# A change to a kernel

A Trainium2 kernel in Tile. Each change is traced through the code before it is run; then its result is given, and at the end why.

## The inputs

From the reference program:

~~~python
D_MODEL = 1024
BATCH = 1
SEQ = 2048
DEPTH = 1
CHUNK = 64
RWKV_HEADS = 16
RWKV_HEAD_DIM = 64
RWKV_WIDTH = RWKV_HEADS * RWKV_HEAD_DIM
DECAY_LORA = 64
ICLR_LORA = 64
S5_GROUPS = 32
S5_GROUP_DIM = 16
S5_WIDTH = S5_GROUPS * S5_GROUP_DIM
S5_STATE = 64
SHIFT_WIDTH = 3 * RWKV_WIDTH + DECAY_LORA + ICLR_LORA
IN_WIDTH = SHIFT_WIDTH + RWKV_WIDTH + 2 * S5_WIDTH + 2 * D_MODEL
SPLIT_POINTS = (SHIFT_WIDTH,
                SHIFT_WIDTH + RWKV_WIDTH,
                SHIFT_WIDTH + RWKV_WIDTH + S5_WIDTH,
                SHIFT_WIDTH + RWKV_WIDTH + 2 * S5_WIDTH,
                SHIFT_WIDTH + RWKV_WIDTH + 2 * S5_WIDTH + D_MODEL)
RWKV_SPLITS = (RWKV_WIDTH, 2 * RWKV_WIDTH, 3 * RWKV_WIDTH, 3 * RWKV_WIDTH + DECAY_LORA)
RMS_EPS = 1e-6
LNX_EPS = 64e-5
DT_MIN = 1e-3
DT_MAX = 1e-1
kernel_name = 'rwkv7_s5_gated_hybrid_block'
_first_inputs = setup_inputs
_narrow_inputs = setup_inputs
~~~

The reference program's inputs, by name, type and shape:

~~~text
x: float32 [1, 2048, 1024]
norm_g: float32 [1, 1024]
w_in: float32 [1, 1024, 7296]
mu_shift: float32 [1, 3200]
w0: float32 [1, 1024]
w_up: float32 [1, 64, 1024]
a0: float32 [1, 1024]
a_up: float32 [1, 64, 1024]
k_k: float32 [1, 1024]
k_a: float32 [1, 1024]
r_k: float32 [1, 16, 64]
lnx_g: float32 [1, 1024]
lnx_b: float32 [1, 1024]
lam_re: float32 [1, 32, 64]
lam_im: float32 [1, 32, 64]
log_dt: float32 [1, 32]
b_re: float32 [1, 32, 64, 16]
b_im: float32 [1, 32, 64, 16]
c_re: float32 [1, 32, 16, 64]
c_im: float32 [1, 32, 16, 64]
d_skip: float32 [1, 32, 16]
w_glu: float32 [1, 512, 1024]
b_glu: float32 [1, 1024]
p_a: float32 [1, 1024, 1024]
p_b: float32 [1, 512, 1024]
w_out: float32 [1, 1024, 1024]
final_g: float32 [1024]
~~~

## The kernel

This version passes the check below. Parts that the changes do not touch are left out, as marked.

~~~python
import math
from itertools import chain
from contextlib import ExitStack
import concourse.bass as bass
import concourse.tile as tile
from concourse import mybir
from concourse._compat import with_exitstack
from concourse.masks import make_identity
F32 = mybir.dt.float32
F32R = mybir.dt.float32r
AF = mybir.ActivationFunctionType
ALU = mybir.AluOpType
PSUM = bass.MemoryType.PSUM
DRAM = bass.MemoryType.DRAM
P = 128
T = 2048
D = 1024
NP = 8
TB = 512
NTB = T // TB
C = 64
NC = TB // C
G = 32
GB = 4
SC = 8
NCH = T // SC
EH = math.exp(-0.5)
MAGIC = 12582912.0
RATE = 7.0
SKIP = ()
SOLVE = 6
GAP = 4
LAG = 4
KEEP = 1
SG0 = 2
SG1 = 24
NE0 = 2
ALT = 2
LAG2 = 5
YJ = 28
P1 = 13
P2 = 21
TAIL = 1.3
# ... lines 44 to 46 left out
class Woven:
    def __init__(self, eng):
        self.eng, self.chain, self.due = eng, iter(()), 0
    def step(self):
        if self.due and next(self.chain, 0) == 0:
            self.due = 0
        self.due = max(self.due - 1, 0)
    def catch_up(self, left=0):
        while self.due > left:
            self.step()
    def __getattr__(self, name):
        f = getattr(self.eng, name)
        def call(*a, **kw):
            r = f(*a, **kw)
            self.step()
            return r
        return call
# ... lines 64 to 95 left out
):
# ... lines 97 to 103 left out
    const = ctx.enter_context(tc.tile_pool(name="const", bufs=1))
    wp = ctx.enter_context(tc.tile_pool(name="wp", bufs=2))
    psg = ctx.enter_context(tc.tile_pool(name="psg", bufs=2, space=PSUM))
    psm = ctx.enter_context(tc.tile_pool(name="psm", bufs=3, space=PSUM))
    dram = ctx.enter_context(tc.tile_pool(name="dram", bufs=1, space=DRAM))
    def dtile(name, shape):
        return dram.tile(shape, F32, tag=name, name=name)
# ... lines 111 to 118 left out
    def ctile(name, shape, dt=F32):
        return const.tile(shape, dt, tag=name, name=name)
# ... lines 121 to 123 left out
    ones = wp.tile([P, 4, P], F32, tag="raw", name="ones")[:, 0, :]
# ... lines 125 to 147 left out
    def params():
        prows = wp.tile([P, 4, P], F32, tag="raw", name="prows")[0:101, 0, :]
# ... lines 150 to 157 left out
        pps = psm.tile([P, 512], F32, tag="m", name="pps")
# ... lines 159 to 168 left out
    def mu(i):
        return prm[:, i:i + 1]
    def omm(i):
        return pd[:, i:i + 1]
    def col(base, i, tl=None):
        tl = prm if tl is None else tl
        return tl[:, base + i:base + i + 1]
    def dma_w(src, nk, name, alt=False):
        raws = []
        for a in range(0, nk, 4):
            if a and alt:
                raw = hp.tile([P, 4, P], F32, tag="xa", name=f"raw_{name}_{a}")
            else:
                raw = wp.tile([P, 4, P], F32, tag="raw", name=f"raw_{name}_{a}")
            pool.dma_start(out=raw, in_=src[a * P:(a + 4) * P, :].rearrange("(k p) c -> p k c", p=P))
            raws.append(raw)
        return raws
    rest_ = []
    def split_later(hi, lo, src):
        act.copy(hi, src)
        rest_.append(lambda: dve.tensor_tensor(out=lo, in0=src, in1=hi.bitcast(F32), op=ALU.subtract))
    def split_w(raw, name, later=False):
        hi = wp.tile([P, 4, P], F32R, tag="whi", bufs=3, name=f"whi_{name}")
        lo = wp.tile([P, 4, P], F32R, tag="wlo", bufs=3, name=f"wlo_{name}")
        (split_later if later else split)(hi, lo, raw)
        return hi, lo
    def load_w(src, nk, name):
        return [split_w(raw, f"{name}_{i}") for i, raw in enumerate(dma_w(src, nk, name))]
    def gemm_g(ps, w, xs, nk, n=2):
        xhi, xlo = xs
        for k in range(nk):
            hi, lo = w[k // 4]
            pe.matmul(ps, hi[:, k % 4, :], xhi[:, k, :], start=(k == 0), stop=False)
            pe.matmul(ps, hi[:, k % 4, :], xlo[:, k, :], start=False, stop=False)
            pe.matmul(ps, lo[:, k % 4, :], xhi[:, k, :], start=False, stop=(k == nk - 1))
            if k % n == n - 1:
                yield 3 * n
    def gemm(ps, w, xs, nk):
        for _ in gemm_g(ps, w, xs, nk):
            pass
    def split(hi, lo, src, scale=None):
        if scale is None:
            act.copy(hi, src)
            dve.tensor_tensor(out=lo, in0=src, in1=hi.bitcast(F32), op=ALU.subtract)
        else:
            act.activation(out=hi, in_=src, func=AF.Copy, scale=scale)
            dve.scalar_tensor_tensor(out=lo, in0=src, scalar=scale, in1=hi.bitcast(F32), op0=ALU.mult, op1=ALU.subtract)
    phr = ctx.enter_context(ExitStack())
    hp = phr.enter_context(tc.tile_pool(name="hp", bufs=2, side="right"))
    phz = ctx.enter_context(ExitStack())
    zp = phz.enter_context(tc.tile_pool(name="zp", bufs=3, side="right"))
    gp = phz.enter_context(tc.tile_pool(name="gp", bufs=2, side="right"))
    ph1 = ExitStack()
    if True:
        one = ph1.enter_context(tc.tile_pool(name="one", bufs=1))
        phu = ExitStack()
        u1 = phu.enter_context(tc.tile_pool(name="u1", bufs=1, side="right"))
        sm = ph1.enter_context(tc.tile_pool(name="sm", bufs=3))
        pst = phu.enter_context(tc.tile_pool(name="pst", bufs=2, space=PSUM))
        pso = phu.enter_context(tc.tile_pool(name="pso", bufs=1, space=PSUM))
        drx = ph1.enter_context(tc.tile_pool(name="drx", bufs=2, space=DRAM))
        carry = one.tile([P, 25], F32, tag="carry", name="carry")
        pool.memset(carry, 0.0)
        phup = ExitStack()
        up = phup.enter_context(tc.tile_pool(name="up", bufs=2))
        ust = up.tile([P, NP, C], F32, tag="ust", bufs=1, name="ust")
        pool.memset(ust, 0.0)
        HS = (slice(0, 64), slice(64, 128))
        def drain(g):
            for _ in g:
                pass
        selr = one.tile([P, 32], F32, tag="selr", name="selr")
# ... lines 241 to 243 left out
        onec = one.tile([P, 2], F32, tag="onec", name="onec")
# ... lines 245 to 247 left out
        def c3(t):
            return t.rearrange("p (c t) -> p c t", t=C)
        H, XW, XA, Z, GT, U = {}, {}, {}, {}, {}, {}
        def scaled(ss, xs):
            for xq in xs:
                dve.tensor_scalar(out=xq, in0=xq, scalar1=ss[:, 0:1], scalar2=None, op0=ALU.mult)
        def rstd(ss):
            dve.tensor_tensor(out=ss[:, 0:1], in0=ss[:, 0:1], in1=ss[:, 1:2], op=ALU.add)
            dve.tensor_scalar(out=ss[:, 0:1], in0=ss[:, 0:1], scalar1=1.0 / D, scalar2=1e-6, op0=ALU.mult, op1=ALU.add)
            pool.tensor_tensor(out=ss[:, 0:1], in0=ss[:, 0:1], in1=mhalf, op=ALU.pow)
        def turn(tb, j, q, xq):
            hhi, hlo = H[tb]
            ps = psm.tile([P, 4, P], F32, tag="m", name=f"tps_{tb}_{j}_{q}")
            for i in range(4):
                pe.transpose(ps[:, i, :], xq[:, i * P:(i + 1) * P], ident)
            for i in range(4):
                k = 4 * q + i
                hi, lo = hhi[:, k, j * P:(j + 1) * P], hlo[:, k, j * P:(j + 1) * P]
                act.activation(out=hi, in_=ps[:, i, :], func=AF.Copy, scale=col(93, k))
                rest_.append(lambda hi=hi, lo=lo, src=ps[:, i, :], k=k: dve.scalar_tensor_tensor(out=lo, in0=src, scalar=col(93, k), in1=hi.bitcast(F32), op0=ALU.mult, op1=ALU.subtract))
        def new_h(tb):
            H[tb] = tuple(hp.tile([P, 8, TB], F32R, tag=t_, name=f"{t_}{tb}") for t_ in ("hhi", "hlo"))
        def phase_a_early(tb):
            new_h(tb)
            xs, sss = {}, {}
            def load(j):
                for q in range(2):
                    xs[j, q] = zp.tile([P, TB], F32, tag="rk"[q], name=f"x_{tb}_{j}_{q}")
                    sp.dma_start(out=xs[j, q], in_=x[tb * TB + j * P:tb * TB + (j + 1) * P, 512 * q:512 * q + 512])
            def front(j):
                ss = sss[j] = sm.tile([P, 2], F32, tag="ss", name=f"ss_{tb}_{j}")
                for q in range(2):
                    junk = zp.tile([P, TB], F32, tag="v", bufs=4, name=f"junk_{tb}_{j}_{q}")
                    act.activation(out=junk, in_=xs[j, q], func=AF.Square, accum_out=ss[:, q:q + 1])
                rstd(ss)
            NJ = TB // P
# ... lines 284 to 291 left out
            drain(par)
            for j in range(NJ):
                if j + 1 < NJ:
                    scaled(sss[j + 1], (xs[j + 1, 0], xs[j + 1, 1]))
                if j + 2 < NJ:
                    front(j + 2)
                for q in range(2):
                    turn(tb, j, q, xs[j, q])
                    settle()
                if j + 3 < NJ:
                    load(j + 3)
                for q in range(2):
                    load_x(1, j, q)
        XL = {}
        def load_x(tb, j, q):
            if tb < NTB and j < TB // P:
                t0 = tb * TB + j * P
                if tb == 1 and j < 3:
                    pl, tag = u1, ("tha", "G", "kh", "eG", "y", "ysq")[2 * j + q]
                else:
                    pl, tag = gp, "xh"
                XL[tb, j, q] = pl.tile([P, TB], F32, tag=tag, name=f"x_{tb}_{j}_{q}")
                (sp if tb == 1 else pool).dma_start(out=XL[tb, j, q], in_=x[t0:t0 + P, 512 * q:512 * q + 512])
        SS = {}
        def square(tb, j, q):
            if tb == NTB:
                return None
            if q == 0:
                SS[tb, j] = sm.tile([P, 2], F32, tag="ss", name=f"ss_{tb}_{j}")
            ss = SS[tb, j]
            junk = psm.tile([P, 512], F32, tag="m", name=f"junk_{tb}_{j}_{q}")
            act.activation(out=junk, in_=XL[tb, j, q], func=AF.Square, accum_out=ss[:, q:q + 1])
            return ss
        def phase_a_second(tb):
            new_h(tb)
            def front(j):
                if j < TB // P:
                    for q in range(2):
                        ss = square(tb, j, q)
                    rstd(ss)
                    return ss
            ss = front(0)
            yield
            for j in range(TB // P):
                scaled(ss, (XL[tb, j, 0], XL[tb, j, 1]))
                yield
                yield
                turn(tb, j, 0, XL.pop((tb, j, 0)))
                yield
                turn(tb, j, 1, XL.pop((tb, j, 1)))
                ss = front(j + 1)
                yield
        def phase_a_late(tb):
            new_h(tb)
            if (tb, 0, 0) not in XL:
                for q in range(2):
                    load_x(tb, 0, q)
                yield
                yield
            if (tb, 0) not in SS:
                square(tb, 0, 0)
            for j in range(TB // P):
                nxt = (tb, j + 1) if j + 1 < TB // P else (tb + 1 if tb > 1 else NTB, 0)
                ss = square(tb, j, 1)
                rstd(ss)
                yield
                scaled(ss, (XL[tb, j, 0], XL[tb, j, 1]))
                yield
                for q in range(2):
                    turn(tb, j, q, XL.pop((tb, j, q)))
                    load_x(*nxt, q)
                    yield
                square(*nxt, 0)
                yield
        def shift(ps, dst, ci):
            act.activation(out=dst, in_=ps, func=AF.Copy, scale=omm(ci))
            def rest():
                dve.scalar_tensor_tensor(out=dst[:, 1:TB], in0=ps[:, 0:TB - 1], scalar=mu(ci), in1=dst[:, 1:TB], op0=ALU.mult, op1=ALU.add)
                dve.scalar_tensor_tensor(out=dst[:, 0:1], in0=carry[:, ci:ci + 1], scalar=mu(ci), in1=dst[:, 0:1], op0=ALU.mult, op1=ALU.add)
                act.copy(carry[:, ci:ci + 1], ps[:, TB - 1:TB])
            rest_.append(rest)
        late = []
        YA, YL = set(), set()
        DONE = dict(r=0, v=0)
        units = [(p, tb) for half in range(2) for p in range(NP) for tb in (2 * half, 2 * half + 1)]
        NU = len(units)
        def flush():
            for _ in range(len(late)):
                late.pop(0)()
        def settle():
            for _ in range(len(rest_)):
                rest_.pop(0)()
        class Job:
            def __init__(self, src, tbs, name, fin):
                self.src, self.tbs, self.name, self.fin = src, tbs, name, fin
                self.raws, self.w, self.bg, self.end, self.pre, self.need = None, [], None, None, None, None
                self.alt = False
            def dma(self):
                if self.raws is None:
                    self.raws = dma_w(self.src, 8, self.name, self.alt)
            def split(self, i):
                self.dma()
                while len(self.w) <= i:
                    self.w.append(split_w(self.raws[len(self.w)], f"{self.name}_{len(self.w)}", True))
            def run(self):
                pss = [psg.tile([P, TB], F32, tag="g", name=f"p{self.name}_{tb}") for tb in self.tbs]
                if self.pre:
                    self.pre()
                for a in range(2):
                    self.split(a)
                    hi, lo = self.w[a]
                    for i, tb in enumerate(self.tbs):
                        xhi, xlo = H[tb]
                        ps = pss[i]
                        for k in range(4):
                            kk_ = 4 * a + k
                            pe.matmul(ps, hi[:, k, :], xhi[:, kk_, :], start=(kk_ == 0), stop=False)
                            pe.matmul(ps, hi[:, k, :], xlo[:, kk_, :], start=False, stop=False)
                            pe.matmul(ps, lo[:, k, :], xhi[:, kk_, :], start=False, stop=(kk_ == 7))
                            if k == 1:
                                if self.bg:
                                    next(self.bg, None)
                                yield
                        if a == 1:
                            late.append(lambda tb=tb, ps=ps: self.fin(tb, ps))
                        if self.bg:
                            next(self.bg, None)
                        if self.end and a == 1 and tb == self.tbs[-1]:
                            for _ in self.end:
                                settle()
                        yield
        LEFT = [0]
        def stream(js):
            js = list(js)
            LEFT[0] = sum(4 * len(j.tbs) for j in js)
            js[0].split(1)
            settle()
            js[1].dma()
            lastbg = None
            for i, j in enumerate(js):
                nxt = js[i + 1] if i + 1 < len(js) else None
                nx2 = js[i + 2] if i + 2 < len(js) else None
                while j.need and not j.need():
                    flush()
                    settle()
                    if lastbg:
                        next(lastbg, None)
                    yield 1
                lastbg = j.bg
                ny = 4 * len(j.tbs)
                for y, _ in enumerate(j.run()):
                    if y == 0 and nx2 and nx2.alt and nxt.alt:
                        nx2.dma()
                    if y == ny // 4 and nxt:
                        nxt.split(0)
                    if y == ny - 2:
                        if nxt:
                            nxt.split(1)
                        if nx2:
                            nx2.dma()
                    flush()
                    LEFT[0] -= 1
                    yield
                    settle()
            flush()
            settle()
            flush()
            settle()
        def with_bg(js, g, gap, end=True):
            def spaced():
                for _ in g:
                    for _ in range(gap):
                        yield
            b = spaced()
            for j in js:
                j.bg = b
            if end:
                js[-1].end = b
            return js
        def lora(tbs):
            def fin(tb, ps):
                zl = gp.tile([P, TB], F32, tag="sq", name=f"zl{tb}")
                shift(ps, zl, 24)
                XW[tb] = hp.tile([P, TB], F32R, tag="xw", name=f"xw{tb}")
                XA[tb] = hp.tile([P, TB], F32R, tag="xa", name=f"xa{tb}")
                def more():
                    act.activation(out=zl[0:64], in_=zl[0:64], func=AF.Tanh)
                    act.copy(XA[tb][64:128], zl[64:128])
                    act.copy(XW[tb][0:64], zl[0:64])
                    def last():
                        dve.tensor_tensor(out=XA[tb][0:64], in0=zl[64:128], in1=XA[tb][64:128].bitcast(F32), op=ALU.subtract)
                        dve.tensor_tensor(out=XW[tb][64:128], in0=zl[0:64], in1=XW[tb][0:64].bitcast(F32), op=ALU.subtract)
                    rest_.append(last)
                late.append(more)
            j = Job(w_in[:, 3072:3200], tbs, f"lora{tbs[0]}", fin)
            j.need = lambda: tbs[0] < 2 or DONE["r"] > 12 + tbs[0]
            return [j]
        def rkv(p, tbs):
            jobs = []
            for i, key in enumerate(("r", "k", "v")):
                def fin(tb, ps, i=i, key=key):
                    dst = zp.tile([P, TB], F32, tag=key, bufs=4 if key == "v" else 3, name=f"z{key}{tb}_{p}")
                    shift(ps, dst, i * 8 + p)
                    rest_.append(lambda: Z.__setitem__((p, tb, key), dst))
                j = Job(w_in[:, i * D + p * P:i * D + (p + 1) * P], tbs, f"{key}{p}{tbs[0]}", fin)
                last = units.index((p, tbs[-1]))
                j.need = lambda key=key, last=last: last - (4 if key == "v" else 3) < DONE["v" if key == "v" else "r"]
                jobs.append(j)
            return jobs
        base = {"u": 4224, "ga": 3200, "gb": 4736, "ma": 5248, "mb": 6272}
        def extra(kind, i, tbs):
            c0 = base[kind] + i * P
            def fin(tb, ps):
                nm = f"{kind}{i}_{tb}"
                t = gp.tile([P, TB], F32, tag="sq", name="ex" + nm)
                if kind == "gb" or kind == "ga":
                    act.activation(out=t, in_=ps, func=AF.Tanh, scale=0.5)
                    def rest():
                        GA.add((kind, i, tb))
                        dve.scalar_tensor_tensor(out=t, in0=t, scalar=1.0, in1=ps, op0=ALU.add, op1=ALU.mult)
                        pool.dma_start(out=(gb_d if kind == "gb" else ga_d)[tb][i * P:(i + 1) * P, :], in_=t)
                    rest_.append(rest)
                elif kind == "u":
                    tv, pv_ = t.rearrange("p (s c) -> p s c", s=SC), ps.rearrange("p (c s) -> p s c", s=SC)
                    for s in range(SC):
                        act.copy(tv[:, SC - 1 - s, :], pv_[:, s, :])
                    pool.dma_start(out=us_d[i][:, :, tb * 64:(tb + 1) * 64], in_=t.rearrange("p (s c) -> p s c", s=SC))
                else:
                    act.activation(out=t, in_=ps, func=AF.Tanh, scale=0.5)
                    dst = sa_d if kind == "ma" else sb_d
                    pool.dma_start(out=dst[tb][i * P:(i + 1) * P, :], in_=t)
            return Job(w_in[:, c0:c0 + P], tbs, f"{kind}{i}{tbs[0]}", fin)
        def load_ya(tb):
            hhi = hp.tile([P, 8, TB], F32R, tag="hhi", name=f"yhi{tb}")
            hlo = hp.tile([P, 8, TB], F32R, tag="hlo", name=f"ylo{tb}")
            H[NTB + tb] = (hhi, hlo)
            raws = []
            for k in range(9):
                while k < 8 and (k, tb) not in YA:
                    yield
                if k < 8:
                    raws.append(gp.tile([P, TB], F32, tag="xh", name=f"yraw{tb}_{k}"))
                    pool.dma_start(out=raws[k], in_=ya_d[tb][k * P:(k + 1) * P, :])
                    yield
                if k == 8:
                    yield
                    yield
                    yield
                if k:
                    split_later(hhi[:, k - 1, :], hlo[:, k - 1, :], raws[k - 1])
                    yield
            YL.add(tb)
        def stage_a(m, tbs):
            sgs = {}
            def pre():
                for tb in tbs:
                    pl, tag = (hp, "xw") if m % 2 and SG0 <= 8 * tb + m < SG1 else (gp, "sq")
                    sgs[tb] = pl.tile([P, TB], F32, tag=tag, name=f"sg{m}_{tb}")
                    sp.dma_start(out=sgs[tb], in_=sa_d[tb][m * P:(m + 1) * P, :])
            def fin(key, ps):
                tb = key - NTB
                dve.scalar_tensor_tensor(out=sgs[tb], in0=sgs[tb], scalar=1.0, in1=ps, op0=ALU.add, op1=ALU.mult)
                sp.dma_start(out=pa_d[tb][m * P:(m + 1) * P, :], in_=sgs[tb])
            j = Job(p_a[:, m * P:(m + 1) * P], tuple(NTB + tb for tb in tbs), f"pa{m}_{tbs[0]}", fin)
            j.pre, j.alt = pre, 8 * tbs[0] + m >= ALT
            j.need = lambda: DONE["r"] == NU and all(tb in YL for tb in tbs)
            return j
        LW = {}
        GA = set()
        def lora_dma(p):
            lraw = wp.tile([P, 2, P], F32, tag="lraw", bufs=1, name=f"lraw_{p}_{len(LW)}")
            for i, src in enumerate((w_up, a_up)):
                for j in range(2):
                    sp.dma_start(out=lraw[64 * j:64 * j + 64, i, :], in_=src[0, :, p * P:(p + 1) * P])
            return lraw
        def lora_w(p, half, lraw):
            n = f"_{p}_{half}"
            lhi = wp.tile([P, 2, P], F32R, tag="lhi", bufs=1, name="lhi" + n)
            llo = wp.tile([P, P], F32R, tag="llo", bufs=1, name="llo" + n)
            act.copy(lhi, lraw)
            for j in range(2):
                dve.tensor_tensor(out=llo[HS[j]], in0=lraw[HS[j], j, :], in1=lhi[HS[j], j, :].bitcast(F32), op=ALU.subtract)
            LW[p, half] = (lhi, llo)
        def prep1(p, tb):
            n = f"_{p}_{tb}"
            r, k, v = Z[p, tb, "r"], Z[p, tb, "k"], Z.pop((p, tb, "v"))
            xw, xa = XW[tb], XA[tb]
            u = U[p, tb] = dict(v=v)
            lhi, llo = LW[p, tb // 2]
            psi = psm.tile([P, TB], F32, tag="m", name="psi" + n)
            pe.matmul(psi, lhi[:, 1, :], xa, start=True, stop=False)
            pe.matmul(psi, llo[64:128, :], xa[64:128, :], start=False, stop=True)
            th = u1.tile([P, TB], F32, tag="tha", name="tha" + n)
            act.activation(out=th, in_=psi, func=AF.Tanh, bias=col(33, p, pd), scale=0.5)
            psw = psm.tile([P, TB], F32, tag="m", name="psw" + n)
            pe.matmul(psw, lhi[:, 0, :], xw, start=True, stop=False)
            pe.matmul(psw, llo[0:64, :], xw[0:64, :], start=False, stop=True)
            g = u1.tile([P, TB], F32, tag="G", name="G" + n)
            act.activation(out=g, in_=psw, func=AF.Tanh, bias=col(25, p, pd), scale=0.5)
            yield
            act.activation(out=g, in_=g, func=AF.Copy, bias=-EH / 2, scale=-EH / 2)
            sq = gp.tile([P, TB], F32, tag="sq", name="sq" + n)
            kh = u1.tile([P, TB], F32, tag="kh", name="kh" + n)
            act.activation(out=kh, in_=th, func=AF.Identity, bias=col(49, p, pd), scale=col(41, p, pd))
            yield
            act.activation(out=sq, in_=k, func=AF.Square, scale=col(41, p))
            dve.tensor_tensor_scan(out=g, data0=smask.rearrange("p c t -> p (c t)"), data1=g, initial=0.0, op0=ALU.mult, op1=ALU.add)
            yield
            dve.scalar_tensor_tensor(out=th, in0=th, scalar=1.0, in1=k, op0=ALU.add, op1=ALU.mult)
            eg = u1.tile([P, TB], F32, tag="eG", name="eG" + n)
            act.activation(out=eg, in_=g, func=AF.Exp)
            en = g
            act.activation(out=en, in_=g, func=AF.Exp, scale=-1.0)
            yield
            pss = psm.tile([P, TB], F32, tag="m", name="pss" + n)
            for c in range(NC // 2):
                pe.matmul(pss[:, 2 * c:2 * c + 2], sq[:, c * P:(c + 1) * P], onec, start=True, stop=True)
            dve.tensor_tensor(out=kh, in0=k, in1=kh, op=ALU.mult)
            dd = sm.tile([P, NC], F32, tag="dd", name="dd" + n)
            for h in range(2):
                for q in range(2):
                    dve.tensor_scalar(
                        out=dd[HS[h]].rearrange("p (c q) -> p q c", q=2)[:, q],
                        in0=pss[HS[q], 0:NC].rearrange("p (c h) -> p h c", h=2)[:, h], scalar1=1e-24, scalar2=None, op0=ALU.max)
            dve.reciprocal(dd, dd)
            yield
            bk = u1.tile([P, NC, 3, C], F32, tag="BK", name="BK" + n)
            dve.tensor_tensor(out=bk[:, :, 1, :], in0=c3(kh), in1=c3(en), op=ALU.mult)
            dve.scalar_tensor_tensor(out=kh, in0=r, scalar=col(57, p), in1=kh, op0=ALU.mult, op1=ALU.mult)
            yield
            dve.scalar_tensor_tensor(out=bk[:, :, 0, :], in0=c3(th), scalar=col(41, p, pd2), in1=c3(en), op0=ALU.mult, op1=ALU.mult)
            act.copy(bk[:, :, 2, :], bk[:, :, 0, :])
            yield
            dec = sm.tile([P, NC, 1], F32, tag="dec", name="dec" + n)
            dve.tensor_copy(dec, c3(eg)[:, :, C - 1:C])
            ar = up.tile([P, NC, 2 * C], F32, tag="AR", bufs=3, name="AR" + n)
            dve.scalar_tensor_tensor(out=ar[:, :, 1:C], in0=c3(k)[:, :, 1:C], scalar=col(49, p, pd2), in1=c3(eg)[:, :, 0:C - 1], op0=ALU.mult, op1=ALU.mult)
            dve.tensor_scalar(out=ar[:, :, 0:1], in0=c3(k)[:, :, 0:1], scalar1=col(49, p, pd2), scalar2=None, op0=ALU.mult)
            yield
            pool.tensor_tensor(out=ar[:, :, C:2 * C], in0=c3(r), in1=c3(eg), op=ALU.mult)
            u.update(rk=kh, dec=dec, dd=dd, bk=bk, ar=ar)
            DONE["r"] += 1
            yield
        def post1(p, tb):
            n = f"_{p}_{tb}"
            u = U[p, tb]
            po = u["po"]
            y = u1.tile([P, TB], F32, tag="y", name="y" + n)
            act.copy(y, po)
            u["y"] = y
        def post1b(p, tb):
            n = f"_{p}_{tb}"
            u = U[p, tb]
            sq = u1.tile([P, TB], F32, tag="ysq", name="ysq" + n)
            act.activation(out=sq, in_=u["y"], func=AF.Square)
            u["ysq"] = sq
            gt = GT[p, tb] = gp.tile([P, TB], F32, tag="gt", bufs=1, name="gt" + n)
            sp.dma_start(out=gt, in_=ga_d[tb][p * P:(p + 1) * P, :])
        def bcast2(dst, src):
            for h in range(2):
                sp.dma_start(out=dst[HS[h]], in_=src[h].partition_broadcast(64))
        def sums(a, b, i):
            ps = psm.tile([P, TB], F32, tag="m", name=f"sums{i}")
# ... lines 655 to 658 left out
            rows = u1.tile([P, TB], F32, tag="ysq", name=f"rows{i}")
            yield
            sd = drx.tile([4, TB], F32, tag="sd", name=f"sd{i}")
            sd2 = drx.tile([2, TB], F32, tag="sd2", name=f"sd2{i}")
# ... lines 663 to 668 left out
            if b:
                cmp_ = sm.tile([P, 8], F32, tag="cmp", name=f"cmp{i}")
                sp.dma_start(out=cmp_, in_=sd[0:2].rearrange("r (a b) -> (r a) b", b=8))
            if a:
                rkb = U[a]["rkb"] = u1.tile([P, TB], F32, tag="rkv", bufs=3, name=f"rkb{i}")
                bcast2(rkb, sd[2:4])
            yield
            if b:
# ... lines 677 to 679 left out
                rs = U[b]["rs"] = u1.tile([P, TB], F32, tag="ysq", name=f"rs{i}")
# ... lines 681 to 701 left out
        def prep2(p, tb):
# ... lines 703 to 705 left out
            at = up.tile([P, NC, 2, 2 * C], F32, tag="AT", name="AT" + n)
            ld = drx.tile([2, 2, NC, 32, 32], F32, tag="ld", name="ld" + n)
            for c2 in range(NC // 4):
                pas = [psm.tile([P, 4, 2 * C], F32, tag="m", name=f"A{n}_{c2}_{h}") for h in range(2)]
# ... lines 710 to 727 left out
            ix = u1.tile([P, 32, 32], F32, tag="IX", name="IX" + n)
# ... lines 729 to 731 left out
            bt = up.tile([P, NC, 2, C], F32, tag="BT", name="BT" + n)
            for h in range(2):
                pb = psm.tile([P, NC, C], F32, tag="m", name=f"pb{n}_{h}")
# ... lines 735 to 738 left out
            su = up.tile([P, NC, P], F32, tag="SU", name="SU" + n)
            u.update(su=su, at=at, bt=bt)
            pv = psm.tile([P, NC, C], F32, tag="m", name="pv" + n)
# ... lines 742 to 749 left out
            rf = u1.tile([P, 8, 32], F32, tag="RF", name="RF" + n)
            tm = u1.tile([P, 8, 32], F32, tag="TM", name="TM" + n)
# ... lines 752 to 755 left out
            def solve():
                for s in range(31):
                    na, nt = s // 4 + 1, 31 - s
                    raw_dve.tensor_tensor(
                        out=tm[:, 0:na, 0:nt], in0=rf[:, 0:na, s:s + 1].to_broadcast([P, na, nt]),
                        in1=ix[:, s:s + 1, s + 1:32].to_broadcast([P, na, nt]), op=ALU.mult)
                    yield
                    raw_dve.tensor_tensor(out=rf[:, 0:na, s + 1:32], in0=rf[:, 0:na, s + 1:32], in1=tm[:, 0:na, 0:nt], op=ALU.add)
                    yield
# ... lines 765 to 771 left out
            rd = drx.tile([2, 2, NC, 8, 4, 32], F32, tag="rd", name="rd" + n)
# ... lines 773 to 775 left out
            r64 = up.tile([P, NC, C], F32, tag="R64", name="R64" + n)
# ... lines 777 to 784 left out
            t11 = u1.tile([P, NC, 32], F32, tag="TM", name="T11" + n)
            zt = u1.tile([P, NC, 32], F32, tag="RF", name="ZT" + n)
# ... lines 787 to 789 left out
            pz = psm.tile([P, TB], F32, tag="m", name="pz" + n)
# ... lines 791 to 800 left out
            pr = psm.tile([P, TB], F32, tag="m", name="pr" + n)
# ... lines 802 to 809 left out
        def scan(p, tb):
# ... lines 811 to 813 left out
            po = u["po"] = pso.tile([P, TB], F32, tag="o", name="po" + n)
            for c in range(NC):
                dec = decs[:, c, :]
                cur = su[:, c, :]
                px = pst.tile([P, 512], F32, tag="st", name=f"px{n}_{c}")
                for h in range(2):
                    pe.matmul(px[HS[h], 0:C], at[:, c, h, 0:C], cur[:, HS[h]], start=True, stop=True)
                rh = sm.tile([P, C], F32, tag="rh", name=f"rh{n}_{c}")
                dve.tensor_copy(rh, px[:, 0:C])
                us = sm.tile([P, C], F32, tag="us", name=f"us{n}_{c}")
# ... lines 824 to 827 left out
                for h in range(2):
                    pe.matmul(oc[HS[h]], cur[HS[h], HS[h]], ar[HS[h], c, C:2 * C], start=True, stop=False)
                pu = pst.tile([P, 512], F32, tag="st", name=f"pu{n}_{c}")
                for h in range(2):
# ... lines 832 to 835 left out
                pn = pst.tile([P, 512], F32, tag="st", name=f"pn{n}_{c}")
# ... lines 837 to 846 left out
                for h in range(2):
                    pe.matmul(oc[HS[h]], cur[:, HS[h]], at[:, c, h, C:2 * C], start=False, stop=True)
                yield
        MU, AD, SU = ALU.mult, ALU.add, ALU.subtract
        S5 = {}
        def tt(o_, a, b, op):
            dve.tensor_tensor(out=o_, in0=a, in1=b, op=op)
        def ts(o_, a, s1, op0, s2=None, op1=None):
            if op1 is None:
                dve.tensor_scalar(out=o_, in0=a, scalar1=s1, scalar2=None, op0=op0)
            else:
                dve.tensor_scalar(out=o_, in0=a, scalar1=s1, scalar2=s2, op0=op0, op1=op1)
        def s5_setup():
            pages = {}
            def st(name, shape=None, tag=None):
                shape = shape or [P, G]
                n = math.prod(shape[1:])
                key = tag or "r"
                pg = pages.get(key)
                if pg is None or pg[1] + n > TB:
                    pg = pages[key] = [zp.tile([P, TB], F32, tag=key, bufs=4 if key == "v" else 3, name="s5_" + name), 0]
                t_ = pg[0][:, pg[1]:pg[1] + n]
                pg[1] += n
                if len(shape) == 2:
                    return t_
                return t_.rearrange("p (a b) -> p a b", b=shape[2]) if len(shape) == 3 else t_.rearrange("p (a b c) -> p a b c", b=shape[2], c=shape[3])
            lam = u1.tile([G, 2, 2, C], F32, tag="kh", name="lamrows")
# ... lines 874 to 893 left out
            for i, t_ in enumerate((lr, li)):
                ps = psm.tile([P, 512], F32, tag="m", name=f"lamps{i}")
# ... lines 896 to 901 left out
            x1 = u1.tile([P, G, 16], F32, tag="tha", name="x1")
            x2 = u1.tile([P, G, 16], F32, tag="G", name="x2")
            tb3 = u1.tile([P, G, 16], F32, tag="eG", name="tb3")
# ... lines 905 to 948 left out
            def cmul(dr, di, ar_, ai_, br_, bi_, tmp):
                tt(dr, ar_, br_, MU)
                tt(tmp, ai_, bi_, MU)
                tt(di, ar_, bi_, MU)
                tt(dr, dr, tmp, SU)
                yield
                tt(tmp, ai_, br_, MU)
                tt(di, di, tmp, AD)
                yield
# ... lines 958 to 974 left out
            HG = G // 2
# ... lines 976 to 982 left out
            def unit(r, i):
                tt(f1, r, r, MU)
                tt(f2, i, i, MU)
                tt(f1, f1, f2, AD)
                yield
                ts(f1, f1, -0.5, MU, 1.5, AD)
                tt(r, r, f1, MU)
                tt(i, i, f1, MU)
                yield
# ... lines 992 to 1034 left out
            for i, cr in enumerate(crs):
                for a in range(4):
                    ps = psm.tile([P, 512], F32, tag="m", name=f"cps{i}_{a}")
# ... lines 1038 to 1050 left out
            def bc(f):
                return f.unsqueeze(2).to_broadcast([P, G, 16])
# ... lines 1053 to 1064 left out
        def s5_run(gm):
            ph2 = ExitStack()
            s1 = ph2.enter_context(tc.tile_pool(name="s5c", bufs=1))
            sa = ph2.enter_context(tc.tile_pool(name="s5a", bufs=2))
# ... lines 1069 to 1071 left out
            NB = G // GB
            sel = s1.tile([P, SC, P], F32, tag="sel", name="sel")
            CE, CW, TB_ = {}, {}, {}
            pps_ = [s1.tile([P, NCH + 1], F32, tag=f"pp{i}", name=f"pp{i}") for i in range(2)]
            for t_ in pps_:
                dve.memset(t_[:, 0:1], 0.0)
            def tables_e(B):
                cw = s1.tile([P, 2, GB, NCH + 1], F32, tag="cw", name=f"cw{B}")
# ... lines 1080 to 1084 left out
                while m < NCH:
# ... lines 1086 to 1089 left out
                    tmp = s1.tile([P, 2, GB, NCH // 2], F32, tag="cwt", name=f"cwt{B}_{m}")
# ... lines 1091 to 1110 left out
            def spread(b):
                ce = CE[b] = sb.tile([P, 2, GB, NCH + 1], F32, tag="ce", name=f"ce{b}")
                for j in range(2):
                    sp.dma_start(out=ce[HS[j]], in_=CW[b // 2][HS[b % 2]])
            TM_ = {}
            def tables_m(b):
# ... lines 1117 to 1119 left out
                def pw(t_, lo_):
                    return t_[:, lo_:lo_ + SC, gs].rearrange("p s g -> p g s").unsqueeze(2).to_broadcast(shp)
                def cf(t_):
                    return t_[:, gs, :].unsqueeze(3).to_broadcast(shp)
                def comb(dst, lo_, c_a, c_b):
                    tmp = s1.tile(shp, F32, tag="tmp", name=f"tmp{n}_{lo_}")
                    tt(dst, pw(plr, lo_), cf(c_a), MU)
                    yield
                    tt(tmp, pw(pli, lo_), cf(c_b), MU)
                    yield
                    tt(dst, dst, tmp, AD)
                    yield
                ur_ = sa.tile([P, GB, NCH], F32, tag="uR", name="uR" + n)
                r0 = 64 * (b % 2)
                sp.dma_start(out=ur_, in_=us_d[b // 2][r0:r0 + 64].rearrange("(g h) s c -> (h s) g c", h=16))
                i1 = s1.tile(shp, F32, tag="i1", name="i1" + n)
# ... lines 1136 to 1138 left out
                kps = psm.tile([P, GB, 16], F32, tag="m", name="kps" + n)
                for g in range(GB):
                    pe.matmul(kps[:, g, :], i1[:, g].rearrange("p h s -> p (h s)"), cst1[:, GB * b + g, :], start=True, stop=True)
                ps = (psk or psm).tile([P, GB, P], F32, tag="m", name="mps" + n)
# ... lines 1143 to 1145 left out
                m1 = sa.tile([P, GB, P], F32, tag="m1", name="m1" + n)
                m2 = sa.tile([P, GB, P], F32, tag="m2", name="m2" + n)
# ... lines 1148 to 1150 left out
                ks = s1.tile([P, GB, 16], F32, tag="ks", name="ks" + n)
# ... lines 1152 to 1154 left out
                o1 = sb.tile(shp, F32, tag="o1", name="o1" + n)
                o2 = sb.tile(shp, F32, tag="o2", name="o2" + n)
                yield from comb(o1, 1, cst1, cst2)
                tps = (psk or psm).tile([P, SC, GB, 16], F32, tag="m", name="tps" + n)
# ... lines 1159 to 1164 left out
                tk = sb.tile(shp, F32, tag="tk", name="tk" + n)
# ... lines 1166 to 1169 left out
            def head(j):
                b, g = divmod(j, GB)
                m1, m2, ur_ = TM_[b]
                px = PX[j] = psm.tile([P, 2, NCH], F32, tag="m", name=f"px{j}")
                pe.matmul(px[:, 0, :], m1[:, g, :], ur_[:, g, :], start=True, stop=True)
                pe.matmul(px[:, 1, :], m2[:, g, :], ur_[:, g, :], start=True, stop=True)
            def middle(j):
# ... lines 1177 to 1179 left out
                xx = sb.tile([P, 2, NCH], F32, tag="xx", name=f"xx{j}")
# ... lines 1181 to 1189 left out
                yy = sb.tile([P, 2, NCH], F32, tag="yy", name=f"yy{j}")
# ... lines 1191 to 1193 left out
            def tail(j):
                b, g = divmod(j, GB)
                o1, o2, tk, ur_ = TB_[b]
                if j % 2 == 0:
                    PY[j // 2] = psy.tile([P, 2, NCH], F32, tag="y", name=f"py{j}")
                py = PY[j // 2][:, j % 2, :]
                ya_, yb_ = PX2.pop(j)
                pe.matmul(py, tk[:, g].rearrange("p k t -> p (k t)"), ur_[:, g, :], start=True, stop=False)
                pe.matmul(py, o1[:, g].rearrange("p k t -> p (k t)"), ya_, start=False, stop=False)
                pe.matmul(py, o2[:, g].rearrange("p k t -> p (k t)"), yb_, start=False, stop=True)
            def gelu(j):
                b, g = divmod(2 * j, GB)
                yo = hp.tile([P, 2, NCH], F32, tag="xw", name=f"yo{j}")
                act.activation(out=yo, in_=PY.pop(j), func=AF.Gelu_apprx_tanh)
                r0 = 64 * (b % 2) + 16 * g
                if b >= NB - 2:
                    for i in range(2):
                        sp.dma_start(out=YR3[0][r0 + 16 * i:r0 + 16 * i + 16, :], in_=yo[:, i, 0:TB // SC])
                sp.dma_start(out=ys_d[b // 2][r0:r0 + 32].rearrange("(g h) s c -> (h s) g c", h=16), in_=yo)
            def until(g_, done, b):
                while b not in done:
                    next(g_)
# ... lines 1216 to 1232 left out
            sb = phz.enter_context(tc.tile_pool(name="s5b", bufs=2, side="right"))
            psy = ph2.enter_context(tc.tile_pool(name="psy", bufs=2, space=PSUM))
            psk = ph2.enter_context(tc.tile_pool(name="psk", bufs=1, space=PSUM))
# ... lines 1236 to 1246 left out
            YR3.append(gp.tile([P, TB], F32, tag="gt", bufs=1, name="ysraw0_3"))
            for j in range(G + 3):
                b, g = divmod(j, GB)
                if g == 0 and b + 1 < NB and b % 2 == 0:
                    spread(b + 1)
                if g == 2 and b % 2 and b + 1 < NB:
                    drain(te)
                    spread(b + 1)
                mid = middle(j) if j < G else none
                for step in range(5):
                    next(mid, None)
                    if step == 0 and j + 1 < G:
                        until(tm, TM_, (j + 1) // GB)
                        head(j + 1)
                    if step == 2 and 1 <= j <= G:
                        until(tm, TB_, (j - 1) // GB)
                        tail(j - 1)
                    if step == 3:
                        if g == 0 and b + 1 < NB and b:
                            drain(tm)
                            tm = tables_m(b + 1)
                        if g == 0 and b % 2 == 0 and b + 2 < NB:
                            te = tables_e(b // 2 + 1)
                    next(tm, None)
                    next(te, None)
                    settle()
                    if j >= YJ and step in (0, 4):
                        next(ys0, None)
                    if step == 4 and 1 <= j <= G and (j - 1) % 2:
                        gelu((j - 1) // 2)
                    credit += rate
                    while credit >= 1 and LEFT[0] > KEEP:
                        credit -= 1
                        next(gm, None)
# ... lines 1281 to 1285 left out
        NU = len(units)
# ... lines 1287 to 1296 left out
        it = iter(exs)
        def take(n, tbs):
            return [extra(*next(it), tbs) for _ in range(n)]
        pro = with_bg(lora((0,)) + rkv(0, (0,)), phase_a_second(1), 1) + lora((1,)) + rkv(0, (1,))
        pro2 = take(1, h0) + rkv(1, h0)
# ... lines 1302 to 1314 left out
        jobs += [extra(*e, (2,)) for e in xs[-ns:]]
        jobs += with_bg([extra(*e, (3,)) for e in xs[-ns:]], load_ya(0), 1, False)
        jobs += with_bg([stage_a(m, (0,)) for m in range(8)], load_ya(1), 1, False)
        late_jobs = [stage_a(m, (1,)) for m in range(8)]
        jobs += with_bg(late_jobs, load_ya(2), 1, False)
        jobs += with_bg([stage_a(m, (2,)) for m in range(8)], load_ya(3), 1, False)
        jobs += [stage_a(m, (3,)) for m in range(8)]
        ph3 = ctx.enter_context(ExitStack())
        YS, YR3 = {}, []
        def load_ys(tb, ks):
            if tb not in YS:
                if tb:
                    YS[tb] = [e0.tile([P, 4, TB], F32R, tag="ys" + t_, name=f"ys{t_}{tb}") for t_ in ("hi", "lo")]
                else:
                    YS[tb] = [hp.tile([P, 8, TB], F32R, tag="h" + t_, name=f"ys{t_}{tb}") for t_ in ("hi", "lo")]
            hi, lo = YS[tb]
            for k in ks:
                if k == 3 and tb == 0:
                    raw = YR3[0]
                elif tb:
                    raw = e0.tile([P, TB], F32, tag="ysr", bufs=2, name=f"ysraw{tb}_{k}")
                else:
                    raw = gp.tile([P, TB], F32, tag="xh", name=f"ysraw{tb}_{k}")
# ... lines 1338 to 1342 left out
        def load_4(src, name, i):
            pl, tag = ((e3, "raw"), (wp, "raw"), (hp, "xa"))[i]
            raw = pl.tile([P, 4, P], F32, tag=tag, bufs=2, name=f"raw_{name}")
            pool.dma_start(out=raw, in_=src.rearrange("(k p) c -> p k c", p=P))
            return raw
        WG = {}
        def load_glu(h, m, tb):
            if (h, m, tb) not in WG:
                c0 = 512 * (h - 1) + m * P
                WG[h, m, tb] = load_4(w_glu[:, c0:c0 + P], f"glu{h}{m}_{tb}", h % 2 if tb or m > 1 else 1 + (m + h) % 2)
            return WG[h, m, tb]
        with tc.manual_schedule():
# ... lines 1355 to 1357 left out
            while (0, 0, "v") not in Z:
                next(gm)
                if lraw is not None and (0, 0, "r") in Z:
                    lora_w(0, 0, lraw)
                    lraw = None
# ... lines 1363 to 1368 left out
            for n in range(-1, NU + 1):
# ... lines 1370 to 1387 left out
                for slot in range(13 if last else 24):
                    if slot == 0 and b and not last:
                        post1(*b)
                    next(sc, None)
                    if slot == 1 and b and not last:
                        while ("ga", *b) not in GA:
                            next(gm)
                        post1b(*b)
                    if slot >= 1 and slot not in SKIP:
                        next(p2, None)
                    settle()
                    if slot == 3 and (a2 or b):
                        sg = sums(a2, b, f"{n}")
                    if slot in (3, 4, 6 if last else 7, 11):
                        next(sg, None)
                    if a and a[1] % 2 == 0:
                        if slot == 5:
                            lraw = lora_dma(a[0])
                        if slot == 9:
                            lora_w(a[0], a[1] // 2, lraw)
                    if slot == P1 and a:
                        while (*a, "v") not in Z:
                            next(gm)
# ... lines 1411 to 1415 left out
                    if (n, slot) >= (NU - 2, 7):
                        for _ in range(2 * (n - NU) + 5):
                            next(setup, None)
                    if last and not ready:
                        ready = next(s5)
                    credit += TAIL if n >= NU - 1 or n < 0 else rate
# ... lines 1422 to 1434 left out
            e3 = ph3.enter_context(tc.tile_pool(name="e3", bufs=2))
            e0 = ph3.enter_context(tc.tile_pool(name="e0", bufs=1))
# ... lines 1437 to 1445 left out
    if True:
        e2 = ph3.enter_context(tc.tile_pool(name="e2", bufs=2))
        e1 = ph3.enter_context(tc.tile_pool(name="e1", bufs=1))
        pso = ph3.enter_context(tc.tile_pool(name="psout", bufs=1, space=PSUM))
        for tb in range(NTB):
# ... lines 1451 to 1453 left out
            gb = e1.tile([P, 4, TB], F32, tag="gbl", name=f"gbl{tb}")
            sp.dma_start(out=gb, in_=gb_d[tb].rearrange("(k p) t -> p k t", p=P))
            bhi = e1.tile([P, 4, TB], F32R, tag="ybhi", name=f"ybhi{tb}")
            blo = e1.tile([P, 4, TB], F32R, tag="yblo", name=f"yblo{tb}")
            for m in range(4):
                w = [split_w(load_glu(2, m, tb), f"glu2{m}_{tb}")]
                ps = psg.tile([P, TB], F32, tag="g", name=f"pg2{m}_{tb}")
                gemm(ps, w, (hi, lo), 4)
                th = e2.tile([P, TB], F32, tag="gth", name=f"g2th{m}_{tb}")
# ... lines 1463 to 1465 left out
                ps = psg.tile([P, TB], F32, tag="g", name=f"pg1{m}_{tb}")
# ... lines 1467 to 1469 left out
            if tb == 0:
                phr.close()
                wo = ph3.enter_context(tc.tile_pool(name="wo", bufs=1))
                fgb = wo.tile([P, D], F32, tag="fgb", name="fgb")
                sp.dma_start(out=fgb, in_=final_g.partition_broadcast(P))
                whi = wo.tile([P, 8, D], F32R, tag="wohi", name="wohi")
                wlo = wo.tile([P, 8, D], F32R, tag="wolo", name="wolo")
                for k in range(8):
                    raw = e2.tile([P, 8, P], F32, tag="xres", name=f"woraw{k}")
# ... lines 1479 to 1481 left out
            mhi = e1.tile([P, 8, TB], F32R, tag="mhi", name=f"mhi{tb}")
            mlo = e1.tile([P, 8, TB], F32R, tag="mlo", name=f"mlo{tb}")
            for m in range(8):
                w = [split_w(load_4(p_b[:, m * P:(m + 1) * P], f"pb{m}_{tb}", m % 2), f"pb{m}_{tb}")]
                ps = psg.tile([P, TB], F32, tag="g", name=f"ppb{m}_{tb}")
                gemm(ps, w, (bhi, blo), 4)
                sg = e2.tile([P, TB], F32, tag="sgb", name=f"sgb{m}_{tb}")
                sp.dma_start(out=sg, in_=sb_d[tb][m * P:(m + 1) * P, :])
                pa = e2.tile([P, TB], F32, tag="pal", name=f"pal{m}_{tb}")
# ... lines 1491 to 1494 left out
            for j in range(TB // P):
                t0 = tb * TB + j * P
                js = slice(j * P, (j + 1) * P)
                xt = e2.tile([P, D], F32, tag="xres", name=f"xres{tb}_{j}")
                sp.dma_start(out=xt, in_=x[t0:t0 + P, :])
                for q in range(2):
                    ps = pso.tile([P, TB], F32, tag=f"out{q}", name=f"pout{tb}_{j}_{q}")
                    qs = slice(q * 512, (q + 1) * 512)
                    for k in range(8):
                        pe.matmul(ps, mhi[:, k, js], whi[:, k, qs], start=(k == 0), stop=False)
                        pe.matmul(ps, mhi[:, k, js], wlo[:, k, qs], start=False, stop=False)
                        pe.matmul(ps, mlo[:, k, js], whi[:, k, qs], start=False, stop=(k == 7))
                    dve.tensor_tensor(out=xt[:, qs], in0=xt[:, qs], in1=ps, op=ALU.add)
                sq = e2.tile([P, D], F32, tag="osq", bufs=1, name=f"osq{tb}_{j}")
                ss = e2.tile([P, 1], F32, tag="oss", name=f"oss{tb}_{j}")
# ... lines 1510 to 1514 left out
_INS = ['x', 'norm_g', 'w_in', 'mu_shift', 'w0', 'w_up', 'a0', 'a_up', 'k_k', 'k_a', 'r_k', 'lnx_g', 'lnx_b',
        'lam_re', 'lam_im', 'log_dt', 'b_re', 'b_im', 'c_re', 'c_im', 'd_skip', 'w_glu', 'b_glu', 'p_a', 'p_b',
        'w_out', 'final_g']
_OUTS = [((1, 2048, 1024), 'float32')]
def kernel(**inputs):
# ... lines 1520 to 1523 left out
    from concourse.bass_utils import run_bass_kernel_spmd as _run
    nc = _bacc.Bacc("TRN2", target_bir_lowering=False, num_devices=1)
    arrays, args = {}, []
    for name in _INS:
        a = _np.ascontiguousarray(inputs[name])
        arrays[f"in_{name}_dram"] = a
        args.append(nc.dram_tensor(f"in_{name}_dram", a.shape, _mybir.dt.from_np(a.dtype), kind="ExternalInput").ap())
    for i, (shape, dtype) in enumerate(_OUTS):
        dt = _mybir.dt.from_np(_np.dtype(dtype))
        args.append(nc.dram_tensor(f"out_{i}_dram", shape, dt, kind="ExternalOutput").ap())
# ... lines 1534 to 1539 left out
~~~

## The check

Each version is built for the chip and then run in the instruction-level simulator with its race detector on. The run must end, and the outputs must be finite and agree with the reference within bounds. A version can fail by a data race, a semaphore race, a deadlock, NaN or inf, wrong values, a read of memory that it has not written, or a refusal by the build. The simulator fills memory that was never written with NaN and refuses most reads of bytes that still belong to an earlier tile. Tile gives a tile its slot at its first write; tiles of one tag take their slots in the order in which the code first writes them, while other ready work may be reordered; a deadlock over slots is found when the kernel is built.

## Change 1, to the kernel above

~~~diff
--- before.py
+++ after.py
@@ -389,6 +389,9 @@
             def dma(self):
                 if self.raws is None:
                     self.raws = dma_w(self.src, 8, self.name, self.alt)
+                    if self.pre and self.alt:
+                        self.pre()
+                        self.pre = None
             def split(self, i):
                 self.dma()
                 while len(self.w) <= i:
~~~

### Trace

1. The diff has one hunk, in `Job.dma`. When a job with a `pre` and `alt` set gets its weight DMAs, `self.pre()` also runs there, and `self.pre = None` stops the later call in `run`. Only `stage_a` sets `pre` (`j.pre, j.alt = pre, 8 * tbs[0] + m >= ALT`). So the `sg` tiles move in time: `gp` tag "sq" or `hp` tag "xw", loaded on SP from `sa_d`. Shapes, indices and PSUM stay the same.

2. When does the moved call run? `stream` calls `nx2.dma()` at y == 0 if `nx2.alt and nxt.alt`, otherwise at y == ny-2. A job with one `tb` has ny = 4: y 0 and 2 follow k == 1, y 1 and 3 end a half. So `pre` of job i+2 now comes inside job i. Formerly it came at the start of job i+2. The `fin` of job i joins `late` before y = 3 and is flushed there, after the new `pre`.

3. Could the `sgs` lookup or the `sa_d` data be missing? `sgs` is filled in the same closure before `fin`. The earliest moved call is for (tb 0, m 2), at y = 2 of (0, 0). By then every `extra` job, the last ones `extra(*e, (3,))`, has run and been flushed, so its `sa_d` write is traced earlier. `self.pre = None` prevents a second tile. This closes.

4. Could a moved "xw" write come while `XW` is still needed? Job (0, 0) starts only when `DONE["r"] == NU`, and `prep1` counts that after reading `XW`. No moved call precedes that job's run. This closes too.

5. First trips on "sq". `gp` has `bufs=2`. Job (0,0) takes one slot in `run`; `pre` of (0,2) at y = 2 takes the other, last held by an `extra` tile whose store is already issued. (0,1) is not `alt` and goes to "sq" because 1 < `SG0`; its `pre` follows `fin` of (0,0), which gave a slot back. At y = 0 of (0,1), (0,3) takes "xw". At y = 0 of (0,2), (0,4) takes the slot that (0,1) left. At most two "sq" tiles are live.

6. A middle trip, (1,3): index 11, odd, "xw". At its y = 0, (1,5) takes the second "xw" slot, and both stay held until the flush at y = 3. `gelu` also takes "xw" tiles for `yo`, and these are stored on SP. If `s5_run` places a `gelu` between those yields, `yo` has no slot until a store written later on SP. Whether the steps coincide depends on `rate` and lines left out, so this is possible but not settled.

7. The end of the list. For tb = 3 the index is 24 to 31, and `SG0 <= 8 * tb + m < SG1` with `SG1 = 24` is false. Every tile goes to "sq".
At y = 0 of (2,6): (2,6) holds one slot and (3,0) takes the other.
At y = 3 of (2,6): its `fin` stores, and its slot can return.
At y = 0 of (2,7), which is itself on "xw": (3,1) takes that slot. "sq" now holds (3,0) and (3,1).
At y = 0 of (3,0): `nx2` is (3,2), both flags are true, and `pre` asks for a third "sq" tile.
Formerly (3,2) asked after `fin` of both (3,0) and (3,1).

8. Can that third load get a slot? The oldest holder is (3,0). Its release needs the `scalar_tensor_tensor` and `sp.dma_start(out=pa_d[tb][m * P:(m + 1) * P, :], in_=sgs[tb])`, both from the flush at y = 3. The load is `sp.dma_start(out=sgs[tb], in_=sa_d[tb]...)`, written at y = 0 on the same SP queue. The code runs under `with tc.manual_schedule():`, whose name says the written order is kept. The Trainium skill states in its DMA page that DMA engines do not wait on semaphores; the issuing sequencer waits before dispatch. SP therefore stands at the load of (3,2), while the store that frees (3,0) lies behind it. (3,1) is released later still, by another SP store. The cycle is closed.

9. Could another user free a slot? `prep1` and the `extra` jobs, the other "sq" users, are finished, and both slots belong to (3,0) and (3,1). Nothing printed breaks the cycle.

10. Weighing: the tb = 3 cycle follows from fixed counts, three live tiles on two slots with the freeing store behind the waiting load on SP. The `yo` collision of step 6 would show as the same kind of failure, perhaps earlier. No wrong data is reached, since the third tile gets no slot. The remaining doubt is whether the manual schedule lets a later SP store pass. The forecast is a deadlock over slots, probably found by the build.

Verdict before the run: it deadlocks (chance of passing: 5 in 100).

### Result

The version deadlocked.

~~~text
DeadlockException: Deadlock detected!
Tile cw2_26379 (needed by I-26380, InstTensorCopy from kernel.py::1085) is waiting for a slot of tag 'cw' of pool 's5c' (bufs=1); all of that tag's slots are held by cw1_26035.
Tile sg2_3_26338 (needed by I-26339, InstDMACopy from kernel.py::553) is waiting for a slot of tag 'sq' of pool 'gp' (bufs=2); all of that tag's slots are held by sg0_3_26051, sg1_3_26196.
Tile raw_pa3_3_4_26474 (needed by I-26475, InstDMACopy from kernel.py::183) is waiting for a slot of tag 'xa' of pool 'hp' (bufs=2); all of that tag's slots are held by raw_pa1_3_4_26194, raw_pa2_3_4_26336.
If the tiles on a line above must be live at the same time, raise bufs= for their tag or give some of them another tag.
  line 1537, in kernel: with _tile.TileContext(nc) as tc:
~~~

## Trying a fix

Step 7 found it: `sg2_3` is its third "sq" tile, while `sg0_3` and `sg1_3` hold both slots of `gp`. A repair must limit the lead to one job; raising `SG1` instead would put two "xw" tiles in the way of `gelu`.

~~~diff
--- before.py
+++ after.py
@@ -390,9 +390,9 @@
                 if self.raws is None:
                     self.raws = dma_w(self.src, 8, self.name, self.alt)
-                    if self.pre and self.alt:
-                        self.pre()
-                        self.pre = None
             def split(self, i):
                 self.dma()
+                if self.pre and self.alt:
+                    self.pre()
+                    self.pre = None
                 while len(self.w) <= i:
                     self.w.append(split_w(self.raws[len(self.w)], f"{self.name}_{len(self.w)}", True))
~~~

`nxt.split(0)` runs at y == 1 of the job before, after the flush at y == 3 of the job before that. At most two "sq" tiles then live, and each waiting load follows the store that frees its slot. The `sa_d` write also stays earlier. Of "xw", stage jobs hold at most one slot, so `yo` keeps the other. The remaining risk is a left-out user of these tags; it weighs little. Chance of passing: 90 in 100.

The patched version passed the check.

The pass fits the count of at most two live "sq" tiles with a lead of one job, though a pass does not show the count itself; the patched version was not run on a chip. The patch cures the fault, but gives up a job's lead at every `alt` job. "must limit the lead to one job" is too strict: tags alternate for indices 2 to 23, so by the same count a lead of two jobs below index `SG1` would also leave at most two "sq" tiles live. That count leaves step 6's question about "xw" open. That `gelu` would meet two "xw" tiles rests on left-out lines.

## Why change 1 failed

The rule, from Tile's slot rule and the message, is that a tile whose tag has no free slot cannot start until a holder of that tag is released; where the freeing store and the waiting load are both on the SP queue under `tc.manual_schedule()`, as here, the store has to be written ahead of the load. Before the change, `pre` ran at the start of a job's own `run`, after the flush of the previous job's `fin`, so the store that frees the slot was always written first.

On a chip. The build stops while the instructions are being ordered, so no program exists and nothing reaches a chip.

The trace in hindsight. Step 7's count together with step 8's queue order decided it. One false detail, in step 9: "`prep1` and the `extra` jobs, the other "sq" users" leaves out `lora`, whose `zl` also takes `gp` tag "sq"; those jobs run long before, so the conclusion holds. Step 8 rested partly on the name `manual_schedule`; the result settles that the later SP store did not free the slot. Step 6's doubt about `yo` on "xw" leaned on left-out lines. No "xw" line appears in the message, so that was not the fault reported. The patched version does not test it: its stage jobs hold at most one "xw" slot at a time.

To carry over. When a tile's load is moved earlier in a pipeline of jobs, count the live tiles per tag at the list's end, where a range test may stop alternating tags, and check whether the store that frees a slot is written behind the waiting load on the same queue.
